# A change to a kernel

A Trainium2 kernel in raw Bass. Each change is traced through the code before it is run; then its result is given, and at the end why.

## The inputs

From the reference program:

~~~python
D_MODEL = 1024
BATCH = 1
SEQ = 512
DEPTH = 1
DEC_BATCH = 8
DEC_SEQ = 16
PAST_LEN = 256
CHUNK = 64
N_MEM = 256
H_A = 8
HD_A = 128
H_KV = 2
H_IDX = 16
D_IDX = 64
TOPK_MAX = 256
Q_BLOCK = 128
H_G = 4
DK_G = 128
DV_G = 256
GATE_RANK = 16
GATE_TEMP = 16.0
H_M = 4
HD_M = 256
N_GROUPS = 4
E_PER_GROUP = 8
N_EXPERTS = N_GROUPS * E_PER_GROUP
D_EXPERT = 256
TOP_E = 2
MOE_BLOCK = 128
N_BRANCH = 3
EPS = 1e-6
NEG_INF = -1e30
SPLITS = (H_A * HD_A, H_KV * HD_A, H_KV * HD_A,
          H_IDX * D_IDX, D_IDX, H_IDX,
          H_G * DK_G, H_G * DK_G, H_G * DV_G,
          GATE_RANK, H_G * DV_G,
          H_M * HD_M,
          N_BRANCH * D_MODEL)
D_IN = sum(SPLITS)
kernel_name = 'hybrid_stream_dsa_gla_hmoe'
_drawn_inputs = setup_inputs
def setup_inputs(seed: int = 0) -> dict:
    key = jax.random.key(seed)
    ks = iter(jax.random.split(key, 48))
    nrm = lambda shape, scale=1.0: jax.random.normal(next(ks), shape, jnp.float32) * scale
    gain = lambda shape: 1.0 + 0.1 * nrm(shape)
    D = D_MODEL
    return {
        'x_prompt': nrm((BATCH, SEQ, D)),
        'x_sample': nrm((DEC_BATCH, DEC_SEQ, D)),
        'mem_prompt': nrm((BATCH, N_MEM, D)),
        'cache_k': nrm((DEPTH, DEC_BATCH, PAST_LEN, H_KV, HD_A)),
        'cache_v': nrm((DEPTH, DEC_BATCH, PAST_LEN, H_KV, HD_A)),
        'cache_idx_k': nrm((DEPTH, DEC_BATCH, PAST_LEN, D_IDX)),
        'state_gla': nrm((DEPTH, DEC_BATCH, H_G, DK_G, DV_G)),
        'cache_mem_k': nrm((DEPTH, DEC_BATCH, N_MEM, H_M, HD_M)),
        'cache_mem_v': nrm((DEPTH, DEC_BATCH, N_MEM, H_M, HD_M)),
        'attn_norm_g': gain((DEPTH, D)),
        'w_in': nrm((DEPTH, D, D_IN), D ** -0.5),
        'q_norm_g': gain((DEPTH, HD_A)),
        'k_norm_g': gain((DEPTH, HD_A)),
        'idx_k_norm_g': gain((DEPTH, D_IDX)),
        'w_gla_gate_up': nrm((DEPTH, GATE_RANK, H_G * DK_G), GATE_RANK ** -0.5),
        'b_gla_gate_up': nrm((DEPTH, H_G * DK_G), 0.1),
        'gla_out_norm_g': gain((DEPTH, DV_G)),
        'mem_norm_g': gain((DEPTH, D)),
        'w_mem_kv': nrm((DEPTH, D, 2 * H_M * HD_M), D ** -0.5),
        'mem_q_norm_g': gain((DEPTH, HD_M)),
        'mem_k_norm_g': gain((DEPTH, HD_M)),
        'w_branch_a': nrm((DEPTH, H_A * HD_A, D), (H_A * HD_A) ** -0.5),
        'w_branch_g': nrm((DEPTH, H_G * DV_G, D), (H_G * DV_G) ** -0.5),
        'w_branch_m': nrm((DEPTH, H_M * HD_M, D), (H_M * HD_M) ** -0.5),
        'w_out': nrm((DEPTH, D, D), D ** -0.5),
        'ffn_norm_g': gain((DEPTH, D)),
        'w_group_router': nrm((DEPTH, D, N_GROUPS), D ** -0.5),
        'b_group_router': nrm((DEPTH, N_GROUPS), 0.01),
        'w_expert_router': nrm((DEPTH, D, N_EXPERTS), D ** -0.5),
        'b_expert_router': nrm((DEPTH, N_EXPERTS), 0.01),
        'w_exp_gate': nrm((DEPTH, N_EXPERTS, D, D_EXPERT), D ** -0.5),
        'w_exp_up': nrm((DEPTH, N_EXPERTS, D, D_EXPERT), D ** -0.5),
        'w_exp_down': nrm((DEPTH, N_EXPERTS, D_EXPERT, D), D_EXPERT ** -0.5),
    }
def setup_inputs(seed=0):
    import zlib
    import numpy as np
    out = dict(_drawn_inputs(seed))
    spreads = {}
    factors = {}
    for name, (base, spread) in spreads.items():
        noise = np.random.default_rng([zlib.crc32(name.encode()), seed]).standard_normal(out[name].shape)
        drawn = base * np.exp(spread * noise) if base else spread * noise
        out[name] = __import__('jax').numpy.asarray(drawn.astype(out[name].dtype))
    for name, factor in factors.items():
        out[name] = (out[name] * factor).astype(out[name].dtype)
    return out
~~~

## The kernel

This version passes the check below. Parts that the changes do not touch are left out, as marked.

~~~python
from contextlib import ExitStack
import concourse.bass as bass
from concourse import mybir
F32 = mybir.dt.float32
I32 = mybir.dt.int32
U32 = mybir.dt.uint32
ALU = mybir.AluOpType
ACT = mybir.ActivationFunctionType
AX_X = mybir.AxisListType.X
P = 128
BANK = 512
CHUNK = 64
EPS = 1e-6
NEG = -1e30
TAKEN = -3e38
GATE_TEMP = 16.0
TOPK_MAX = 256
def build(nc, a, o):
    _, TP, D = a["x_prompt"].shape
    B, TB, _ = a["x_sample"].shape
    TS = B * TB
    PAST = a["cache_k"].shape[2]
    KV, HD = a["cache_k"].shape[3:]
    DI = a["cache_idx_k"].shape[3]
    M, HM, HDM = a["cache_mem_k"].shape[2:]
    HG, DK, DV = a["state_gla"].shape[2:]
    RANK = a["w_gla_gate_up"].shape[1]
    HA = a["w_branch_a"].shape[1] // HD
    NG = a["w_group_router"].shape[2]
    NE, _, DF = a["w_exp_gate"].shape[1:]
    EPG = NE // NG
    D_IN = a["w_in"].shape[2]
    HI = (D_IN - (HA + 2 * KV) * HD - DI - 2 * HG * DK - 2 * HG * DV - RANK - HM * HDM - 3 * D) // (DI + 1)
    KD = D // P
    T = TP + TS
    NTP = TP // P
    NT = T // P
    NM = M // P
    TOPK_P = min(TOPK_MAX, TP // 4)
    TOPK_S = min(TOPK_MAX, (PAST + TB) // 4)
    GQ = HA // KV
    PB = PAST // P
    KS = PAST + TS
# ... lines 44 to 47 left out
    (C_QA, C_KA, C_VA, C_QI, C_KI, C_WI, C_QG, C_KG, C_VG, C_LR, C_GO, C_QM, C_GB) = offs
# ... lines 49 to 55 left out
    w_in = a["w_in"][0].rearrange("(k p) c -> p k c", p=P)
    w_mem = a["w_mem_kv"][0].rearrange("(k p) c -> p k c", p=P)
    w_out = a["w_out"][0].rearrange("(k p) c -> p k c", p=P)
    w_br = [a["w_branch_" + n][0].rearrange("(k p) c -> p k c", p=P) for n in "gma"]
# ... lines 60 to 65 left out
    with ExitStack() as ctx:
# ... lines 67 to 70 left out
        HTW, MGW, RGW, TWW = KD * (T + M), KD * T, 2 * KD * BANK, 4 * KD * P
# ... lines 72 to 75 left out
        hT = bulk[:, 0:HTW].rearrange("p (k t) -> p k t", k=KD)
        region_m = bulk[:, HTW:HTW + MGW]
        merged = region_m.rearrange("p (k t) -> p k t", k=KD)
        region_r = bulk[:, HTW + MGW:HTW + MGW + RGW]
        ring = [region_r[:, s * KD * BANK:(s + 1) * KD * BANK].rearrange("p (k c) -> p k c", k=KD) for s in range(2)]
        region_t = bulk[:, HTW + MGW + RGW:]
        tw = [region_t[:, s * KD * P:(s + 1) * KD * P].rearrange("p (k c) -> p k c", k=KD) for s in range(4)]
# ... lines 83 to 86 left out
        arena = sb("arena", 80 * 256)
        def cut(region, kib, words):
            w0 = int(kib * 256)
            return region[:, w0:w0 + words]
        work_w = [(t + 1) * P for t in range(NTP)] + [KS]
        work_all = sb("work_all", sum(work_w))
        work = [work_all[:, sum(work_w[:t]):sum(work_w[:t + 1])] for t in range(NT)]
        mix = sb("mix", 4 * T)
        sg = [mix[:, q * T:(q + 1) * T] for q in range(2)]
        prod = [mix[:, (2 + q) * T:(3 + q) * T] for q in range(2)]
# ... lines 97 to 99 left out
        ident, cum_p, suf_p, cum_s, suf_s, before, ones, other, tri = (cst[:, n * P:(n + 1) * P] for n in range(9))
# ... lines 101 to 124 left out
        ps = [ctx.enter_context(nc.psum_tensor(f"ps{n}", [P, BANK], F32)) for n in range(8)]
# ... lines 126 to 139 left out
        goT = cut(arena, 20, KD * T).rearrange("p (k t) -> p k t", k=KD)
        vg = cut(arena, 40, NT * HG * DV).rearrange("p (t c) -> p t c", t=NT)
        la = cut(arena, 60, NT * HG * DK).rearrange("p (t c) -> p t c", t=NT)
        glrT = cut(arena, 70, T)
# ... lines 144 to 152 left out
        state_s = [cut((region_r, region_t)[b % 2], 4 * (b // 2), HG * DV).rearrange("p (h v) -> p h v", h=HG) for b in range(B)]
        kdm = [la[:, NTP, :], mix[:, 2 * HG * DV:2 * HG * DV + BANK]]
        on = mix[:, HG * DV:2 * HG * DV]
        mv = cut(arena, 0, NM * D).rearrange("p (m c) -> p m c", m=NM)
        mkT = cut(arena, 8, KD * M).rearrange("p (k m) -> p k m", k=KD)
        qmT = cut(arena, 16, KD * T).rearrange("p (k t) -> p k t", k=KD)
        pmT = cut(arena, 36, NM * HM * TP).rearrange("p (m h t) -> p m h t", m=NM, h=HM)
        mkn = cut(arena, 56, NM * D).rearrange("p (m c) -> p m c", m=NM)
        zq = cut(arena, 52, 2 * KD * TS).rearrange("p (e x y t) -> p e x y t", e=2, x=KD, y=B // 2)
        pm = [cut(arena, 60, HM * M), mix[:, 0:HM * M]]
        om_s = mix[:, HM * M:2 * HM * M]
        kmT = [cut(region_r, 16 + 8 * n, KD * M).rearrange("p (k m) -> p k m", k=KD) for n in range(2)]
        kvb = [x.rearrange("p (m c) -> p m c", m=NM) for x in (cut(arena, 64, NM * D), cut(arena, 72, NM * D),
                                                               cut(region_r, 0, NM * D), cut(region_r, 8, NM * D))]
        vlate = [x.rearrange("p (m c) -> p m c", m=NM) for x in (cut(arena, 8, NM * D), cut(region_r, 16, NM * D),
                                                                 cut(region_r, 24, NM * D))]
        qaT = cut(arena, 0, KD * T).rearrange("p (k t) -> p k t", k=KD)
        kT = cut(arena, 20, KV * T).rearrange("p (k t) -> p k t", k=KV)
        va = cut(arena, 25, NT * KV * HD).rearrange("p (t c) -> p t c", t=NT)
        kn = cut(arena, 30, NT * KV * HD).rearrange("p (t c) -> p t c", t=NT)
        kc = cut(arena, 35, B * PB * KV * HD).rearrange("p (b s c) -> p b s c", b=B, s=PB)
        kcT = cut(arena, 51, B * KV * PAST).rearrange("p (b k s) -> p b k s", b=B, k=KV)
        paT = [cut(arena, 51 + 8 * n, 4 * BANK).rearrange("p (s h t) -> p s h t", s=4, h=GQ) for n in range(2)]
# ... lines 176 to 182 stand in the diff
        h2T = cut(arena, 60, KD * T).rearrange("p (k t) -> p k t", k=KD)
        g_ffn = tw[0].rearrange("p k c -> p (k c)")
        NR = NG + NE
        w_rt = tw[1].rearrange("p k c -> p (k c)")[:, 0:KD * NR].rearrange("p (k c) -> p k c", k=KD)
        b_rt = tw[2].rearrange("p k c -> p (k c)")[:, 0:NR]
        rti = sb("rti", 64, I32)
# ... lines 189 to 207 left out
        hs = [cut(arena, 4 * n, D) for n in range(3)]
# ... lines 209 to 212 left out
        ysl = [cut(arena, 46 + 4 * n, D) for n in range(2)]
        yg = [[cut(bulk, 8 * t + 4 * j, D) for j in range(2)] for t in range(NT)]
        x_in = [sem(f"x_in{t}") for t in range(3)]
        ring_in = [sem(f"ring_in{s}") for s in range(2)]
        tw_in = [sem(f"tw_in{s}") for s in range(4)]
# ... lines 218 to 225 left out
        t_full = [sem(f"t_full{s}") for s in range(4)]
# ... lines 227 to 233 left out
        sq_ok, qn_ok, qT_full, qT_ok, kv_ok = (sem(n) for n in ("sq_ok", "qn_ok", "qT_full", "qT_ok", "kv_ok"))
# ... lines 235 to 246 left out
        sg_ok = [sem(f"sg_ok{q}") for q in range(2)]
        m_prod = [sem(f"m_prod{q}") for q in range(2)]
        merged_ok = sem("merged_ok")
# ... lines 250 to 262 left out
        lg_full, lg_ok, pr_ok, prn_ok, prT_full, prT_ok, oa_full, oa_ok = (
            sem(n) for n in ("lg_full", "lg_ok", "pr_ok", "prn_ok", "prT_full", "prT_ok", "oa_full", "oa_ok"))
# ... lines 265 to 282 left out
        plan("vg", w_in, C_VG, HG * DV // BANK, every)
        plan("mk", w_mem, 0, D // BANK, mems)
        plan("mv", w_mem, D, D // BANK, mems)
        plan("qm", w_in, C_QM, HM * HDM // BANK, every)
        plan("kv", w_in, C_KA, 1, every)
        plan("qa", w_in, C_QA, HA * HD // BANK, every)
        plan("out", w_out, 0, D // BANK, every)
        NORMED = ("mk", "qm", "kv", "qa")
        index = {kind: [n for n, it in enumerate(items) if it[0] == kind] for kind in ("vg", "mk", "mv", "qm", "kv", "qa", "out")}
# ... lines 292 to 297 left out
        def item_out(n):
            if n in normed:
                return qn_ok, normed.index(n) + 1
            if n in by_act:
                return n_free_act, by_act.index(n) + 1
            return x1_ok, index["out"].index(n) + 1
        def normed_before(kind):
            return normed.index(index[kind][-1]) + 1
        U_QI, U_QK, U_GO, U_MERGE = 1, 3, 5, [7, 11, 15]
        rows_in, ROWS_IN = tw_in[0:3], 16 * (U_MERGE[2] + 3)
        yg_in = st_in + kvb_in[0:2]
        YG_IN = [16 * B // 2, 16 * B // 2, 0] + [16 * 4, 16 * 3]
        def v_tile(b):
            if 4 <= b < 7:
                return vlate[b - 4], vlate_in[b - 4], 16
            return (kvb[0], kvb_in[0], 16 * 4) if b == 7 else (kvb[b], kvb_in[b], 16 * 3)
        def k_group(n):
            return (kmA_ok, n // 2 + 1) if n % 2 == 0 else (kmD_ok, KMD + n // 2 + 1)
# ... lines 316 to 321 stand in the diff
            return [(e, 2 * pp + q, 2 * hp + j) for j in range(2) for q in range(2)]
        def oT_bank(n):
            return {NT - 2: (6, 7), NT - 1: (0, 2)}.get(n, (0, 1))
        def o_part(n, h):
            return ps[3 + (2 * n + h // 2 + 2) % 3][:, (h % 2) * DV:(h % 2 + 1) * DV]
        block = ctx.enter_context(nc.Block())
        @block.sync
        def _(sp):
# ... lines 330 to 333 left out
            sp.dma_start(wsm[:, :, 0:DI + HI], w_in[:, :, C_KI:C_KI + DI + HI]).then_inc(wsm_in, 16)
            sp.dma_start(wsm[:, :, DI + HI:], w_in[:, :, C_LR:C_LR + RANK]).then_inc(wsm_in, 16)
            def narrow_job(col, u):
                with sp.Fori(0, 2) as i:
                    for s in range(4):
                        at = sp.snap(i * (4 * P) + (col + s * P))
                        sp.wait_ge(t_full[s], i + u)
                        sp.dma_start(tw[s], w_in[:, :, bass.ds(at, P)]).then_inc(tw_in[s], 16)
            def merge_job(br, u):
                with sp.Fori(0, 4) as i:
                    for q in range(2):
                        sp.wait_ge(t_full[2 * q + 1], i + u)
                        sp.dma_start(tw[2 * q + 1], w_br[br][:, :, bass.ds(i * (2 * P) + q * P, P)]).then_inc(tw_in[2 * q + 1], 16)
                        sp.wait_ge(t_full[2 * q], i + u)
                        sp.dma_start(tw[2 * q], w_in[:, :, bass.ds(i * (2 * P) + (C_GB + BR_GATE[br] * D + q * P), P)])\
                          .then_inc(tw_in[2 * q], 16)
            def wide_fill(f):
                if f >= 2:
                    sp.wait_ge(n_full, last_item[f - 2] + 1)
                src, col = fills[f]
                sp.dma_start(ring[f % 2], src[:, :, col:col + BANK]).then_inc(ring_in[f % 2], 16)
            narrow_job(C_QI, U_QI)
            wide_fill(0)
            wide_fill(1)
# ... lines 358 to 363 left out
                    sp.dma_start(o["state_s"][0, b].rearrange("h k v -> k h v"), state_s[b]).then_inc(st_out[e], 16)
            sp.wait_ge(st_out[1], 16 * B // 2)
            merge_job(0, U_MERGE[0])
            sp.wait_ge(st_out[0], 16 * B // 2)
            for f in range(2, 8):
                wide_fill(f)
# ... lines 370 to 378 stand in the diff
            sp.dma_start(w_rt[:, :, 0:NG], a["w_group_router"][0].rearrange("(p k) g -> p k g", p=P)).then_inc(rtw_in, 16)
            sp.dma_start(w_rt[:, :, NG:NR], a["w_expert_router"][0].rearrange("(p k) g -> p k g", p=P)).then_inc(rtw_in, 16)
            sp.dma_start(b_rt[:, 0:NG], a["b_group_router"].partition_broadcast(P)).then_inc(rtw_in, 16)
            sp.dma_start(b_rt[:, NG:NR], a["b_expert_router"].partition_broadcast(P)).then_inc(rtw_in, 16)
            def load_gate_up(e):
# ... lines 384 to 424 left out
        def _(pe):
            mm, tr = nc.tensor.matmul, nc.tensor.transpose
            for s in range(4):
                pe.sem_inc(t_full[s], 1)
            pe.wait_ge(const_ok, N_IDENT)
            for t in range(NT + NM):
                pe.wait_ge(xn_ok, t + 1)
                for h in range(2):
# ... lines 433 to 435 left out
                    for k in range(4):
                        last = tr(ps[n % 2][:, k * P:(k + 1) * P], xt[:, t, (4 * h + k) * P:(4 * h + k + 1) * P], ident)
# ... lines 438 to 441 left out
            for t in range(NT):
                if t >= 2:
                    pe.wait_ge(kid_ok, t - 1)
                for k in range(KD):
                    last = mm(ps[2 + t % 2][:, 0:DI + HI], hT[:, k, t * P:(t + 1) * P], wsm[:, k, 0:DI + HI],
                              start=k == 0, stop=k == KD - 1)
                last.then_inc(kiw_full, 1)
            for k in range(KD):
                mm(ps[4][0:RANK, 0:TP], wsm[:, k, DI + HI:], hT[:, k, 0:TP], start=k == 0, stop=k == KD - 1)
            for k in range(KD):
                last = mm(ps[5][0:RANK, 0:TS], wsm[:, k, DI + HI:], hT[:, k, TP:T], start=k == 0, stop=k == KD - 1)
            last.then_inc(glr_full, 1)
            pe.wait_ge(kid_ok, NT)
            for t in range(NT):
                last = tr(ps[6 + t // 4][:, (t % 4) * P:(t % 4 + 1) * P], kid[:, t, :], ident)
            last.then_inc(kidT_full, 1)
            def narrow_job(u):
                with pe.Fori(0, 2) as i:
                    for s in range(4):
                        b = 2 * (s % 2)
                        pe.wait_ge(tw_in[s], i * 16 + u * 16)
                        if s >= 2:
                            pe.wait_ge(t_free[s - 2], i + (u + 1))
                        else:
                            pe.wait_ge(t_free[s + 2], i + u)
                        for k in range(KD):
                            mm(ps[b][:, 0:TP], tw[s][:, k, :], hT[:, k, 0:TP], start=k == 0, stop=k == KD - 1)
# ... lines 469 to 475 stand in the diff
                    for k in range(KD):
                        mm(ps[4 * q + 1][:, 0:TP], tw[2 * q][:, k, :], hT[:, k, 0:TP], start=k == 0, stop=k == KD - 1)
                        last = mm(ps[4 * q + 3][:, 0:TS], tw[2 * q][:, k, :], hT[:, k, TP:T],
                                  start=k == 0, stop=k == KD - 1)
                    last.then_inc(t_full[2 * q], 1)
                    if type(i) is int and q == 0:
                        if before_branch is not None:
                            before_branch()
                        pe.wait_ge(*ready)
                    pe.wait_ge(tw_in[2 * q + 1], i * 16 + u * 16)
                    for k in range(KD):
                        mm(ps[4 * q][:, 0:TP], tw[2 * q + 1][:, k, :], src[:, k, 0:TP], start=k == 0, stop=k == KD - 1)
                        last = mm(ps[4 * q + 2][:, 0:TS], tw[2 * q + 1][:, k, :], src[:, k, TP:T],
                                  start=k == 0, stop=k == KD - 1)
                    last.then_inc(t_full[2 * q + 1], 1)
                for q in range(2):
                    block_step(0, q)
# ... lines 493 to 498 stand in the diff
                src = {"mk": mkn[:, t % NM, c * BANK:(c + 1) * BANK], "kv": kn[:, t, :]}.get(kind, qn[j % 2])
                pe.wait_ge(qn_ok, j + 1)
                if j >= 2:
                    pe.wait_ge(qT_ok, j - 1)
                for k in range(KV if kind == "kv" else 4):
                    last = tr(ps[6 + j % 2][:, k * P:(k + 1) * P], src[:, k * P:(k + 1) * P], ident)
                last.then_inc(qT_full, 1)
            def project(kinds, hooks={}, before_last=None):
                lag = None
                for n, (kind, f, t, c) in enumerate(items):
                    if kind not in kinds:
                        continue
                    if n in hooks:
                        hooks[n]()
                    lhs, tok = (merged, t * P) if kind == "out" else (hT, t * P + T * (kind in ("mk", "mv")))
                    if f != items[n - 1][1] or n == 0:
                        pe.wait_ge(ring_in[f % 2], 16 * (f // 2 + 1))
                    if n >= 2:
                        pe.wait_ge(*item_out(n - 2))
                    for k in range(KD):
                        last = mm(ps[4 + n % 2][:, :], lhs[:, k, tok:tok + P], ring[f % 2][:, k, :],
                                  start=k == 0, stop=k == KD - 1)
                    last.then_inc(n_full, 1)
                    if lag is not None:
                        item_transposes(lag)
                    lag = n if n in normed else None
                if lag is not None and before_last is not None:
                    before_last()
                if lag is not None:
                    item_transposes(lag)
# ... lines 529 to 673 left out
            pe.wait_ge(n_free_act, len(index["vg"]))
# ... lines 675 to 692 left out
            for q in range(2):
                pe.wait_ge(m_prod[q], 4 + 1)
# ... lines 695 to 720 left out
            def cache_logits(b):
# ... lines 722 to 724 left out
                if b == 0:
                    pe.wait_ge(qT_ok, normed_before("qm"))
# ... lines 727 to 746 left out
            project(("mk", "mv", "qm"), before_last=lambda: cache_transposes(0))
            pe.wait_ge(qT_ok, normed_before("qm") - 4)
            pe.wait_ge(qn_ok, normed_before("qm"))
# ... lines 750 to 764 left out
            for x in range(KD):
                last = tr(ps[6 + x // 4][:, (x % 4) * P:(x % 4 + 1) * P], pm[0][:, x * P:(x + 1) * P], ident)
# ... lines 767 to 773 left out
                mem_values(n)
            pe.wait_ge(os_ok, OS + 2)
            for x in range(KD):
                last = tr(ps[6 + x // 4][:, (x % 4) * P:(x % 4 + 1) * P], om_s[:, x * P:(x + 1) * P], ident)
            last.then_inc(osT_full, 1)
            pe.wait_ge(om_ok, KD)
# ... lines 780 to 789 stand in the diff
                    for s in range(PB):
                        last = tr(ps[b % 2][:, (k * PB + s) * P:(k * PB + s + 1) * P], kc[:, b, s, k * P:(k + 1) * P], ident)
                last.then_inc(kcT_full, 1)
            pe.wait_ge(kcT_ok, B)
# ... lines 794 to 800 stand in the diff
                    last.then_inc(lsT_full, 1)
            pe.wait_ge(lsT_ok, KV * PB)
            pe.wait_ge(vc_in, 16 * B)
            def attend_transposes(n):
                j, h = n // HA, n % HA
# ... lines 806 to 815 stand in the diff
                    return
# ... lines 817 to 825 stand in the diff
                        last = mm(dst[:, :], va[:, s, k * P:(k + 1) * P], pT[:, s, :, :], start=s == 0, stop=s == nb - 1)
                else:
                    mm(dst[:, :], va[:, NTP, k * P:(k + 1) * P], pT[:, PB, :, :], start=True, stop=False)
                    out = dst[:, :].rearrange("p (h t) -> p h t", h=GQ)
                    for b in range(B):
                        for s in range(PB):
                            last = mm(out[:, :, b * TB:(b + 1) * TB], kc[:, b, s, k * P:(k + 1) * P],
                                      pT[:, s, :, b * TB:(b + 1) * TB], start=False, stop=(b, s) == (B - 1, PB - 1))
                last.then_inc(oa_full, 1)
            n = 0
# ... lines 836 to 844 stand in the diff
                        for s in range(PB):
# ... lines 846 to 861 stand in the diff
            project(("out",))
            n = 0
            for t in range(NT):
                pe.wait_ge(h2_ok, t + 1)
                for h in range(2):
                    if n >= 2:
                        pe.wait_ge(h2T_ok, n - 1)
                    for k in range(4):
                        last = tr(ps[n % 2][:, k * P:(k + 1) * P], h2[:, t, (4 * h + k) * P:(4 * h + k + 1) * P], ident)
# ... lines 871 to 965 left out
        def _(act):
# ... lines 967 to 975 left out
            for n in range(2 * (NT + NM)):
                act.wait_ge(xT_full, n + 1)
                t, h = n // 2, n % 2
                go(hT[:, 4 * h:4 * h + 4, t * P:(t + 1) * P], ps[n % 2][:, :].rearrange("p (k t) -> p k t", k=4),
                   ACT.Copy).then_inc(hT_ok, 1)
# ... lines 981 to 987 left out
            go(glrT[0:RANK, 0:TP], ps[4][0:RANK, 0:TP], ACT.Copy)
            go(glrT[0:RANK, TP:T], ps[5][0:RANK, 0:TS], ACT.Copy).then_inc(glr_ok, 1)
            act.wait_ge(kidT_full, 1)
            go(kiT[:, 0:TP], ps[6][:, :], ACT.Copy)
            go(kiT[:, TP:T], ps[7][:, 0:TS], ACT.Copy).then_inc(kiT_ok, 1)
            def narrow_out(dst, func, u):
                with act.Fori(0, 2) as i:
                    for s in range(4):
                        b = 2 * (s % 2)
                        act.wait_ge(t_full[s], i + (u + 1))
                        go(dst[:, bass.ds(i * 4 + s, 1), 0:TP], ps[b][:, 0:TP].unsqueeze(1), func)
                        go(dst[:, bass.ds(i * 4 + s, 1), TP:T], ps[b + 1][:, 0:TS].unsqueeze(1), func).then_inc(t_free[s], 1)
            def gates(u, m):
                with act.Fori(0, 4) as i:
                    for q in range(2):
                        act.wait_ge(m_prod[q], i + (4 * m + 1))
# ... lines 1004 to 1009 stand in the diff
                act.wait_ge(qT_full, j + 1)
                src = ps[6 + j % 2][:, :].rearrange("p (k t) -> p k t", t=P)
                tok = slice(t * P, (t + 1) * P)
                if kind == "mk":
                    last = go(mkT[:, 4 * c:4 * c + 4, tok], src, ACT.Copy)
                elif kind == "kv":
                    last = go(kT[:, :, tok], src[:, 0:KV, :], ACT.Copy)
                elif kind == "qa":
                    last = go(qaT[:, 4 * c:4 * c + 4, tok], src, ACT.Copy, scale=gcol_q)
                elif t < NTP:
                    for d in range(2):
                        last = go(qmT[:, 4 * c + d:4 * c + 4:2, tok], src[:, d::2, :], ACT.Copy, scale=gcol_qm[:, d:d + 1])
                else:
                    act.wait_ge(zq_ok, ZQ + 1)
                    for d in range(2):
                        for e in range(2):
                            half = slice(e * TB, (e + 1) * TB)
                            last = go(zq[:, e, 4 * c + d:4 * c + 4:2, :, half],
                                      src[:, d::2, :].rearrange("p k (y t) -> p k y t", t=2 * TB)[:, :, :, half],
                                      ACT.Copy, scale=gcol_qm[:, d:d + 1])
                last.then_inc(qT_ok, 1)
            def project_out(kinds, hooks={}, before_last=None):
                lag = None
                for n, (kind, f, t, c) in enumerate(items):
# ... lines 1034 to 1038 left out
                    src = ps[4 + n % 2]
                    if n in by_act:
                        dst = (vg if kind == "vg" else mv)[:, t, c * BANK:(c + 1) * BANK]
                        go(dst, src[:, :], ACT.Copy).then_inc(n_free_act, 1)
                    else:
# ... lines 1044 to 1049 left out
                        go(sq[j % 2][:, 0:w], src[:, 0:w], ACT.Square).then_inc(sq_ok, 1)
# ... lines 1051 to 1067 left out
            for g in range(4):
                act.wait_ge(ciT_full, g + 1)
                go(ciT[:, 2 * g:2 * g + 2, :], ps[g % 2][:, :].rearrange("p (b s) -> p b s", b=2), ACT.Copy).then_inc(ciT_ok, 1)
            for g in range(4):
                act.wait_ge(ciT_full, 4 + g + 1)
                go(wB[:, 4 * g:4 * g + 4, :], ps[2 + g % 2][:, :].rearrange("p (h t) -> p h t", h=4), ACT.Copy).then_inc(ciT_ok, 1)
# ... lines 1074 to 1076 left out
            go(zabs, zabs, ACT.Exp, scale=-1.0).then_inc(act_step, 1)
            act.wait_ge(act_step, 1)
            go(zabs, zabs, ACT.Ln, bias=1.0).then_inc(act_step, 1)
            def decayed(n):
# ... lines 1081 to 1088 left out
                go(enb, ps[0][:, :].rearrange("p (h t) -> p h t", h=HG), ACT.Exp, scale=-1.0).then_inc(eb_ok, 1)
                act.wait_ge(suf_full, n + 1)
                go(kdf, ps[1][:, :].rearrange("p (h t) -> p h t", h=HG), ACT.Exp).then_inc(kdf_ok, 1)
# ... lines 1092 to 1120 left out
            for q in range(2):
                act.wait_ge(m_prod[q], 4 + 1)
            def cache_transposed(b):
                if b >= 2:
                    act.wait_ge(lms_full, LMS + b - 1)
                for g in (0, 2):
                    n = 4 * b + g
                    act.wait_ge(kmT_full, n + 1)
                    go(kmT[b % 2][:, 2 * g:2 * g + 2, :], ps[n % 2][:, :].rearrange("p (k m) -> p k m", k=2), ACT.Copy)                        .then_inc(kmA_ok, 1)
# ... lines 1130 to 1144 left out
            def mem_valued(n):
                act.wait_ge(om_full, n + 1)
                go(qmT[:, n, 0:TP], ps[om_bank[n % 4]][:, :], ACT.Copy).then_inc(om_ok, 1)
# ... lines 1148 to 1158 left out
            for e in range(2):
                half = slice(e * TB, (e + 1) * TB)
                last = go(zq[:, e, 0:4, :, half], ps[6][:, :].rearrange("p (x y t) -> p x y t", x=4, t=2 * TB)[:, :, :, half], ACT.Copy)
# ... lines 1162 to 1165 left out
            go(om_s[:, 0:BANK], ps[2][:, :], ACT.Copy).then_inc(os_ok, 1)
# ... lines 1167 to 1169 left out
            for d in range(2):
                last = go(qmT[:, d::2, TP:TP + 2 * 32].rearrange("p h (y t) -> p h y t", t=32),
                          ps[6][:, :].rearrange("p (y d h t) -> p d h y t", y=2, d=2, h=HM)[:, d], ACT.Copy)
            last.then_inc(osT_ok, 1)
            gates(U_MERGE[1], 1)
            for q in range(2):
                act.wait_ge(m_prod[q], 8 + 1)
            project_out(("kv", "qa"))
            for b in range(B):
                act.wait_ge(kcT_full, b + 1)
# ... lines 1180 to 1193 stand in the diff
                act.wait_ge(lg_ok, n + 1)
                if n >= 3:
                    act.wait_ge(prT_full, n - 2)
                go(pr[n % 3][:, 0:w], lg[n % 3][:, 0:w], ACT.Exp, bias=nmx[:, n % 4:n % 4 + 1], scale=HD ** -0.5,
# ... lines 1198 to 1206 stand in the diff
            n = 0
            for t in range(NT):
                for h in range(2):
                    act.wait_ge(h2T_full, n + 1)
                    go(h2T[:, 4 * h:4 * h + 4, t * P:(t + 1) * P], ps[n % 2][:, :].rearrange("p (k t) -> p k t", k=4),
                       ACT.Copy).then_inc(h2T_ok, 1)
                    n += 1
            act.wait_ge(rt_step, 1)
            go(ge5, gs5, ACT.Exp).then_inc(act_step, 1)
            act.wait_ge(rt_step, 3)
            go(rs5[7], rs5[6], ACT.Exp).then_inc(act_step, 1)
            def rows_out(s, at, w):
                for g in range(2):
                    act.wait_ge(hsT_full, at + g)
                    go(hsT[s][:, 4 * g:4 * g + 4, 0:w], ps[g][:, :].rearrange("p (k t) -> p k t", k=4)[:, :, 0:w], ACT.Copy)\
# ... lines 1222 to 1225 left out
            def hid_out(s, at, w):
                act.wait_ge(hidT_full, at)
                go(hidT[s][:, :, 0:w], ps[4 + s][:, 0:DF].rearrange("p (f t) -> p f t", f=NF)[:, :, 0:w], ACT.Copy).then_inc(hidT_ok, 1)
# ... lines 1229 to 1243 left out
        def _(dve):
            v = nc.vector
            steps = [0]
            def link(ins):
                steps[0] += 1
                ins.then_inc(dve_step, 1)
                dve.wait_ge(dve_step, steps[0])
# ... lines 1251 to 1259 left out
            for q in range(2):
                dve.sem_inc(m_prod[q], 1)
# ... lines 1262 to 1272 left out
            for t in range(NT):
                dve.wait_ge(kiss_ok, t + 1)
                rstd(rsk[:, t:t + 1], ssk[:, t:t + 1], DI)
                src = ps[2 + t % 2]
# ... lines 1277 to 1279 left out
                v.tensor_scalar(wi[:, t, :], src[:, DI:DI + HI], HI ** -0.5 * DI ** -0.5, None, ALU.mult).then_inc(kid_ok, 1)
# ... lines 1281 to 1304 left out
            for b in range(B):
# ... lines 1306 to 1308 left out
                for s in range(PB):
                    for par in range(2):
                        h8 = slice(par * HI // 2, (par + 1) * HI // 2)
                        src = ps[2 * (b % 2) + par][:, s * HI * TB // 2:(s + 1) * HI * TB // 2]
# ... lines 1313 to 1320 left out
            v.tensor_copy(work[NTP][:, 0:PAST], ps[2][:, 0:PAST]).then_inc(scs_ok, 1)
# ... lines 1322 to 1373 left out
            def updated(n):
# ... lines 1375 to 1378 left out
                for h in range(HG):
                    src = ps[6 + h // 2][:, (h % 2) * DV:(h % 2 + 1) * DV]
# ... lines 1381 to 1412 left out
            def merge(u, m):
                with dve.Fori(0, 4) as i:
                    for q in range(2):
                        dve.wait_ge(sg_ok[q], i + (4 * m + 1))
                        dve.wait_ge(t_full[2 * q + 1], i + (u + 1))
                        sum_ = merged[:, bass.ds(i * 2 + q, 1), :]
                        dst = prod[q].unsqueeze(1) if m else sum_
                        v.tensor_tensor(dst[:, :, 0:TP], sg[q][:, 0:TP].unsqueeze(1), ps[4 * q][:, 0:TP].unsqueeze(1), ALU.mult)
                        v.tensor_tensor(dst[:, :, TP:T], sg[q][:, TP:T].unsqueeze(1), ps[4 * q + 2][:, 0:TS].unsqueeze(1), ALU.mult)\
                            .then_inc(m_prod[q], 1)
                        if m:
                            dve.wait_ge(m_prod[q], i + (4 * m + 2))
                            v.tensor_tensor(sum_, sum_, prod[q].unsqueeze(1), ALU.add).then_inc(merged_ok, 1)
# ... lines 1426 to 1493 left out
            for d in range(2):
                last = v.tensor_copy(qmT[:, d::2, TP + 2 * 32:T].rearrange("p h (y t) -> p h y t", t=32),
                                     ps[7][:, :].rearrange("p (y d h t) -> p d h y t", y=2, d=2, h=HM)[:, d])
            last.then_inc(osT_ok, 1)
            merge(U_MERGE[1], 1)
            project_norm(("kv", "qa"))
            def attend_max(n):
                t = s_tiles[n // HA]
# ... lines 1502 to 1514 stand in the diff
                w = work_w[s_tiles[n // HA]]
                if n + 1 < NT * HA:
                    attend_max(n + 1)
                dve.wait_ge(pr_ok, n + 1)
                link(v.reciprocal(rsm[:, n % 4:n % 4 + 1], sm[:, n % 4:n % 4 + 1]))
                v.tensor_scalar(pr[n % 3][:, 0:w], pr[n % 3][:, 0:w], rsm[:, n % 4:n % 4 + 1], None, ALU.mult).then_inc(prn_ok, 1)
# ... lines 1521 to 1527 stand in the diff
                _, f, t, c = items[n]
                dve.wait_ge(n_full, n + 1)
                v.tensor_tensor(x1[:, t, c * BANK:(c + 1) * BANK], ps[4 + n % 2][:, :], xr[:, t, c * BANK:(c + 1) * BANK], ALU.add)\
                    .then_inc(x1_ok, 1)
            dve.wait_ge(rtw_in, 80)
            dve.wait_ge(ssf_ok, NT)
            rstd(rsf[:, 0:NT], ssf[:, 0:NT], D)
# ... lines 1535 to 1539 left out
            def first_index(out, x, top, w):
                c = r_tmp[:, :, 0:w]
                link(v.tensor_tensor(c, x, per(top, w), ALU.not_equal))
                link(v.scalar_tensor_tensor(c, c, 1000.0, iota_e[:, :, 0:w], ALU.mult, ALU.add))
                link(v.tensor_reduce(out, c, AX_X, ALU.min))
            dve.wait_ge(rt_full, 1)
            link(v.tensor_tensor(lt, ps[2][:, 0:NT * NR].rearrange("p (t c) -> p t c", t=NT),
                                 b_rt.unsqueeze(1).to_broadcast([P, NT, NR]), ALU.add))
# ... lines 1548 to 1553 left out
            link(v.scalar_tensor_tensor(elm, r_tmp, NEG, lt[:, :, NG:NR], ALU.mult, ALU.add))
# ... lines 1555 to 1557 left out
            link(v.scalar_tensor_tensor(elm, hot0, 3 * NEG, elm, ALU.mult, ALU.add))
# ... lines 1559 to 1561 left out
            v.tensor_tensor(hot_both, hot0, hot1, ALU.add).then_inc(rt_step, 1)
# ... lines 1563 to 1627 left out
        def _(pool):
# ... lines 1629 to 1681 left out
            def states_in(e):
                if e:
                    for s in range(4):
                        pool.wait_ge(t_full[s], U_MERGE[0])
# ... lines 1686 to 1689 left out
            def decayed_k(n):
# ... lines 1691 to 1693 left out
                if t == NTP:
                    pool.wait_ge(qem_ok, 1)
                    pool.wait_ge(qe_ok, 1)
                    src = qe[0].rearrange("p h (y e t) -> p h y e t", y=B // 2, e=2)
# ... lines 1698 to 1722 left out
            pool.wait_ge(qn_ok, normed_before("mk"))
            for m in range(NM):
                g.dma_start(o["mk_p"][0, 0].rearrange("(m p) h d -> m p (h d)", p=P)[m], mkn[:, m, :]).then_inc(mem_out, 16)
            pool.wait_ge(qT_full, normed_before("mk"))
# ... lines 1727 to 1731 left out
            for b in range(4, 2 * B):
# ... lines 1733 to 1742 left out
                else:
                    dst, landed, _ = v_tile(b - B)
                    cached("cache_mem_v", b - B, dst, landed)
            for s in range(4):
                pool.wait_ge(t_full[s], U_MERGE[1] + 4)
            for b in range(B):
                g.dma_start(kc[:, b, :, :], a["cache_k"][0, b].rearrange("(s p) k d -> p s (k d)", p=P)).then_inc(kc_in, 16)
            pool.wait_ge(qn_ok, normed_before("kv"))
            for src, dp, ds in ((kn, "k_p", "k_s"), (va, "v_p", "v_s")):
                g.dma_start(o[dp][0, 0].rearrange("(t p) k d -> p t (k d)", p=P), src[:, 0:NTP, :]).then_inc(kv_out, 16)
                g.dma_start(o[ds][0].rearrange("b t k d -> (b t) (k d)"), src[:, NTP, :]).then_inc(kv_out, 16)
# ... lines 1754 to 1756 left out
            for s in range(4):
                pool.wait_ge(t_full[s], U_MERGE[2] + 4)
# ... lines 1759 to 1799 left out
def kernel(**inputs):
# ... lines 1801 to 1804 left out
    depth, db, past, kv, hd = arrays["cache_k"].shape
    _, tp, _ = arrays["x_prompt"].shape
    _, tb, _ = arrays["x_sample"].shape
# ... lines 1808 to 1822 left out
~~~

## The check

Each version is built for the chip and then run in the instruction-level simulator with its race detector on. The run must end, and the outputs must be finite and agree with the reference within bounds. A version can fail by a data race, a semaphore race, a deadlock, NaN or inf, wrong values, a read of memory that it has not written, or a refusal by the build. The simulator fills memory that was never written with NaN and refuses most reads of bytes that still belong to an earlier tile.

## Change 1, to the kernel above

~~~diff
--- before.py
+++ after.py
@@ -176,7 +176,7 @@
         lsT = cut(arena, 67, KV * PB * BANK).rearrange("p (k s h t) -> p k s h t", k=KV, s=PB, h=GQ)
         lg = [mix[:, q * BANK:(q + 1) * BANK] for q in range(3)]
         pr = [mix[:, (3 + q) * BANK:(4 + q) * BANK] for q in range(2)] + [cut(arena, 75, BANK)]
-        lg_bank, prT_bank = (0, 1, 6), (2, 3, 7)
+        gexp = [cut(region_r, 2.5 * n, T) if n < 6 else cut(arena, 67 + 2.5 * (n - 6), T) for n in range(KD)]
         xr = cut(arena, 0, NT * D).rearrange("p (t d) -> p t d", t=NT)
         x1 = cut(arena, 20, NT * D).rearrange("p (t d) -> p t d", t=NT)
         h2 = cut(arena, 40, NT * D).rearrange("p (t d) -> p t d", t=NT)
@@ -316,6 +316,8 @@
         BR_GATE = [1, 2, 0]
         s_tiles = [NT - 1] + list(range(NTP))
         om_bank = (0, 1, 4, 5)
+        steps_by = [12 + n + 1 + n // 5 + 1 for n in range(NT * HA)]
+        gated_after = [min(n for n in range(NT * HA) if steps_by[n] >= KD * (g + 1)) for g in range(KD - 1)]
         gla_tiles = [NTP] + list(range(NTP))
         def round_of(r):
             e, hp, pp = 1 - r // 4, r // 2 % 2, r % 2
@@ -370,9 +372,19 @@
             merge_job(1, U_MERGE[1])
             for f in range(8, 11):
                 wide_fill(f)
-            merge_job(2, U_MERGE[2])
-            for f in range(11, 13):
-                wide_fill(f)
+            for n in range(KD):
+                s = n % 4
+                sp.wait_ge(t_full[s], U_MERGE[2] + n // 4)
+                c = C_GB + BR_GATE[2] * D + n * P
+                sp.dma_start(tw[s], w_in[:, :, c:c + P]).then_inc(tw_in[s], 16)
+            wide_fill(11)
+            for n in range(KD):
+                s = n % 4
+                sp.wait_ge(t_full[s], U_MERGE[2] + 2 + n // 4)
+                sp.dma_start(tw[s], w_br[2][:, :, n * P:(n + 1) * P]).then_inc(tw_in[s], 16)
+            for q in range(2):
+                sp.wait_ge(m_prod[q], 4 * 2 + 1 + 3)
+            wide_fill(12)
             for s in range(4):
                 sp.wait_ge(t_full[s], U_MERGE[2] + 4)
             sp.dma_start(g_ffn, a["ffn_norm_g"].partition_broadcast(P)).then_inc(rtw_in, 16)
@@ -469,7 +481,7 @@
                             last = mm(ps[b + 1][:, 0:TS], tw[s][:, k, :], hT[:, k, TP:T], start=k == 0, stop=k == KD - 1)
                         last.then_inc(t_full[s], 1)
             def merge_job(u, m, ready, before_branch=None):
-                src = (goT, qmT, qaT)[m]
+                src = (goT, qmT)[m]
                 def block_step(i, q):
                     pe.wait_ge(m_prod[q], i + (4 * m + 1))
                     pe.wait_ge(tw_in[2 * q], i * 16 + u * 16)
@@ -493,6 +505,27 @@
                 with pe.Fori(0, 3) as i:
                     for q in range(2):
                         block_step(pe.snap(i + 1), q)
+            def gate_steps():
+                for n in range(KD):
+                    s, bank, small = n % 4, ps[7 - n % 2], ps[5][:, (n % 2) * TS:(n % 2 + 1) * TS]
+                    pe.wait_ge(tw_in[s], 16 * (U_MERGE[2] + n // 4))
+                    if n >= 2:
+                        pe.wait_ge(sg_ok[n % 2], 8 + n // 2)
+                    for k in range(KD):
+                        mm(bank[:, 0:TP], tw[s][:, k, :], hT[:, k, 0:TP], start=k == 0, stop=k == KD - 1)
+                        last = mm(small, tw[s][:, k, :], hT[:, k, TP:T], start=k == 0, stop=k == KD - 1)
+                        if k == KD - 1:
+                            last.then_inc(t_full[s], 1)
+                        yield
+            def branch_a():
+                for n in range(KD):
+                    s, q = n % 4, n % 2
+                    pe.wait_ge(m_prod[q], 4 * 2 + 1 + n // 2)
+                    pe.wait_ge(tw_in[s], 16 * (U_MERGE[2] + 2 + n // 4))
+                    for k in range(KD):
+                        mm(ps[4 * q][:, 0:TP], tw[s][:, k, :], qaT[:, k, 0:TP], start=k == 0, stop=k == KD - 1)
+                        last = mm(ps[4 * q + 2][:, 0:TS], tw[s][:, k, :], qaT[:, k, TP:T], start=k == 0, stop=k == KD - 1)
+                    last.then_inc(t_full[s], 1)
             def item_transposes(n):
                 kind, _, t, c = items[n]
                 j = normed.index(n)
@@ -780,10 +813,16 @@
             merge_job(U_MERGE[1], 1, (osT_ok, OSTK + 2))
             for q in range(2):
                 pe.wait_ge(m_prod[q], 8 + 1)
-            project(("kv", "qa"))
+            gates = gate_steps()
+            def first_gates():
+                pe.wait_ge(qT_ok, normed_before("qa") - 1)
+                for n in range(4):
+                    next(gates)
+            project(("kv", "qa"), before_last=first_gates)
             pe.wait_ge(qT_ok, normed_before("qa"))
             pe.wait_ge(kc_in, 16 * B)
             for b in range(B):
+                next(gates)
                 if b >= 2:
                     pe.wait_ge(kcT_ok, b - 1)
                 for k in range(KV):
@@ -794,7 +833,7 @@
             for k in range(KV):
                 for s in range(PB):
                     n = k * PB + s
-                    dst = ps[2 + n][:, :].rearrange("p (h t) -> p h t", h=GQ)
+                    dst = ps[(2, 3, 4, 0)[n]][:, :].rearrange("p (h t) -> p h t", h=GQ)
                     for b in range(B):
                         last = mm(dst[:, :, b * TB:(b + 1) * TB], kcT[:, b, k, s * P:(s + 1) * P],
                                   qaT[:, k * GQ:(k + 1) * GQ, TP + b * TB:TP + (b + 1) * TB], start=True, stop=True)
@@ -806,10 +845,10 @@
                 t = s_tiles[j]
                 nb = work_w[t] // P
                 pe.wait_ge(prn_ok, n + 1)
-                if n >= 3:
-                    pe.wait_ge(prT_ok, n - 2)
+                if n >= 2:
+                    pe.wait_ge(prT_ok, n - 1)
                 for s in range(nb):
-                    last = tr(ps[prT_bank[n % 3]][:, s * P:(s + 1) * P], pr[n % 3][:, s * P:(s + 1) * P], ident)
+                    last = tr(ps[2 + n % 2][:, s * P:(s + 1) * P], pr[n % 3][:, s * P:(s + 1) * P], ident)
                 last.then_inc(prT_full, 1)
             def attend_values(n):
                 if n % GQ < GQ - 1:
@@ -817,9 +856,9 @@
                 t, k, w = s_tiles[n // HA], n % HA // GQ, n // GQ
                 nb = work_w[t] // P
                 pe.wait_ge(prT_ok, n + 1)
-                if w >= 2:
-                    pe.wait_ge(oa_ok, w - 1)
-                dst = ps[4 + w % 2]
+                if w:
+                    pe.wait_ge(oa_ok, w)
+                dst = ps[4]
                 pT = paT[w % 2]
                 if t < NTP:
                     for s in range(nb):
@@ -836,9 +875,9 @@
             for j, t in enumerate(s_tiles):
                 for h in range(HA):
                     k = h // GQ
-                    dst = ps[lg_bank[n % 3]]
-                    if n >= 3:
-                        pe.wait_ge(lg_ok, n - 2)
+                    dst = ps[n % 2]
+                    if n >= 2:
+                        pe.wait_ge(lg_ok, n - 1)
                     if t < NTP:
                         last = mm(dst[:, 0:work_w[t]], qaT[:, h, t * P:(t + 1) * P], kT[:, k, 0:work_w[t]], start=True, stop=True)
                     else:
@@ -846,16 +885,22 @@
                             tr(dst[:, s * P:(s + 1) * P], lsT[:, k, s, h % GQ, :], ident)
                         last = mm(dst[:, PAST:KS], qaT[:, h, TP:T], kT[:, k, TP:T], start=True, stop=True)
                     last.then_inc(lg_full, 1)
+                    for _ in range(1 + (n % 5 < 1)):
+                        next(gates)
                     if n >= 3:
                         attend_values(n - 3)
                     if n >= 2:
                         attend_transposes(n - 2)
                     n += 1
             attend_transposes(n - 2)
+            next(gates)
             attend_transposes(n - 1)
+            next(gates)
             attend_values(n - 1)
-            pe.wait_ge(oa_ok, NT * KV - 1)
-            merge_job(U_MERGE[2], 2, (oa_ok, NT * KV))
+            for _ in gates:
+                pass
+            pe.wait_ge(oa_ok, NT * KV)
+            branch_a()
             for q in range(2):
                 pe.wait_ge(m_prod[q], 12 + 1)
             pe.wait_ge(merged_ok, 16)
@@ -1004,6 +1049,10 @@
                         act.wait_ge(t_full[2 * q], i + (u + 1))
                         go(sg[q][:, 0:TP], ps[4 * q + 1][:, 0:TP], ACT.Sigmoid)
                         go(sg[q][:, TP:T], ps[4 * q + 3][:, 0:TS], ACT.Sigmoid).then_inc(sg_ok[q], 1)
+            def gate_exp(n):
+                act.wait_ge(t_full[n % 4], U_MERGE[2] + 1 + n // 4)
+                go(gexp[n][:, 0:TP], ps[7 - n % 2][:, 0:TP], ACT.Exp, scale=-1.0)
+                go(gexp[n][:, TP:T], ps[5][:, (n % 2) * TS:(n % 2 + 1) * TS], ACT.Exp, scale=-1.0).then_inc(sg_ok[n % 2], 1)
             def item_transposed(n):
                 kind, _, t, c = items[n]
                 j = normed.index(n)
@@ -1180,14 +1229,14 @@
                 go(kcT[:, b, :, :], ps[b % 2][:, :].rearrange("p (k s) -> p k s", k=KV), ACT.Copy).then_inc(kcT_ok, 1)
             for n in range(KV * PB):
                 act.wait_ge(lsT_full, n + 1)
-                go(lsT[:, n // PB, n % PB, :, :], ps[2 + n][:, :].rearrange("p (h t) -> p h t", h=GQ), ACT.Copy)\
+                go(lsT[:, n // PB, n % PB, :, :], ps[(2, 3, 4, 0)[n]][:, :].rearrange("p (h t) -> p h t", h=GQ), ACT.Copy)\
                     .then_inc(lsT_ok, 1)
             def attend_transposed(n):
                 nb, w = work_w[s_tiles[n // HA]] // P, n // GQ
                 act.wait_ge(prT_full, n + 1)
                 if w >= 2:
                     act.wait_ge(oa_full, w - 1)
-                go(paT[w % 2][:, 0:nb, n % GQ, :], ps[prT_bank[n % 3]][:, 0:nb * P].rearrange("p (s t) -> p s t", t=P), ACT.Copy)\
+                go(paT[w % 2][:, 0:nb, n % GQ, :], ps[2 + n % 2][:, 0:nb * P].rearrange("p (s t) -> p s t", t=P), ACT.Copy)\
                     .then_inc(prT_ok, 1)
             for n in range(NT * HA):
                 w = work_w[s_tiles[n // HA]]
@@ -1198,9 +1247,11 @@
                    accum_out=sm[:, n % 4:n % 4 + 1]).then_inc(pr_ok, 1)
                 if n >= 2:
                     attend_transposed(n - 2)
+                if n in gated_after:
+                    gate_exp(gated_after.index(n))
             for n in (NT * HA - 2, NT * HA - 1):
                 attend_transposed(n)
-            gates(U_MERGE[2], 2)
+            gate_exp(KD - 1)
             act.wait_ge(x1_ok, 2 * NT)
             for t in range(NT):
                 go(h2[:, t, :], x1[:, t, :], ACT.Square, accum_out=ssf[:, t:t + 1]).then_inc(ssf_ok, 1)
@@ -1502,13 +1553,13 @@
                 dve.wait_ge(lg_full, n + 1)
                 if n >= 3:
                     dve.wait_ge(pr_ok, n - 2)
-                link(v.tensor_tensor_reduce(lg[n % 3][:, 0:work_w[t]], ps[lg_bank[n % 3]][:, 0:work_w[t]], work[t], 1.0, TAKEN,
+                link(v.tensor_tensor_reduce(lg[n % 3][:, 0:work_w[t]], ps[n % 2][:, 0:work_w[t]], work[t], 1.0, TAKEN,
                                             ALU.add, ALU.max, mx[:, n % 4:n % 4 + 1]))
                 v.tensor_scalar(nmx[:, n % 4:n % 4 + 1], mx[:, n % 4:n % 4 + 1], -HD ** -0.5, None, ALU.mult).then_inc(lg_ok, 1)
             def attend_out(w):
                 t, k = s_tiles[w // KV], w % KV
                 dve.wait_ge(oa_full, w + 1)
-                v.tensor_copy(qaT[:, k * GQ:(k + 1) * GQ, t * P:(t + 1) * P], ps[4 + w % 2][:, :].rearrange("p (h t) -> p h t", h=GQ))\
+                v.tensor_copy(qaT[:, k * GQ:(k + 1) * GQ, t * P:(t + 1) * P], ps[4][:, :].rearrange("p (h t) -> p h t", h=GQ))\
                     .then_inc(oa_ok, 1)
             attend_max(0)
             for n in range(NT * HA):
@@ -1521,7 +1572,16 @@
                 if n >= GQ and n % GQ == 2:
                     attend_out(n // GQ - 1)
             attend_out(NT * KV - 1)
-            merge(U_MERGE[2], 2)
+            for n in range(KD):
+                s, q = n % 4, n % 2
+                dve.wait_ge(sg_ok[q], 8 + n // 2 + 1)
+                link(v.tensor_scalar(gexp[n], gexp[n], 1.0, None, ALU.add))
+                link(v.reciprocal(gexp[n], gexp[n]))
+                dve.wait_ge(t_full[s], U_MERGE[2] + 3 + n // 4)
+                v.tensor_tensor(prod[q][:, 0:TP], gexp[n][:, 0:TP], ps[4 * q][:, 0:TP], ALU.mult)
+                v.tensor_tensor(prod[q][:, TP:T], gexp[n][:, TP:T], ps[4 * q + 2][:, 0:TS], ALU.mult).then_inc(m_prod[q], 1)
+                dve.wait_ge(m_prod[q], 4 * 2 + 2 + n // 2)
+                v.tensor_tensor(merged[:, n, :], merged[:, n, :], prod[q], ALU.add).then_inc(merged_ok, 1)
             dve.wait_ge(kv_out, 64)
             dve.wait_ge(xr_in, 64)
             for n in index["out"]:
~~~

### Trace

1. Hunks, in diff order.
   - Views: `lg_bank`/`prT_bank` go. `gexp[0..5]` lie in `region_r` at 2.5 KiB steps, and `gexp[6..7]` lie in the arena at 67 and 69.5 KiB.
   - Tables: `steps_by` and `gated_after`.
   - SP queue: `merge_job(2)` becomes eight gate loads, fill 11, eight branch loads, two `m_prod` waits and fill 12.
   - PE: `merge_job` keeps two sources. `gate_steps` (ps7/ps6/ps5) and `branch_a` (ps0/2/4/6) are new.
   - PE: `first_gates` is hooked into project, with one gate step per cache batch.
   - PE: the lsT banks become (2,3,4,0), the transposes use ps2/3, the values use ps4 and the logits use ps0/1. The remaining gate steps are spread through attention.
   - ACT: `gate_exp`, new banks, and the final `gates` call replaced.
   - DVE: new banks and an open-coded merge with reciprocal.

2. Spaces. T = 640 words is 2.5 KiB, so `gexp[0..5]` fill region_r 0 to 15 KiB, inside ring slot 0 (16 KiB). Could fill 10 (qa, slot 0) still be in use when `gate_exp(0)` writes there? `gate_exp` waits `t_full[0]` >= 16, which PE raises at gate step 8, after every qa matmul. Fill 12 reuses slot 0 after `sp.wait_ge(m_prod[q], 4 * 2 + 1 + 3)` = 12. `m_prod` starts at 1 and stands at 9 after two merges, so 12 means products n = 0..5 are done. That line closes it. `gexp[6..7]` cover arena 67 to 72, over lsT (67 to 75). lsT is last read by PE for heads n = 0..7, and gate 6 finishes at n = 35.

3. Counts for tw. `t_full[s]` is 15 on entry. Gate n raises it to 16 + n//4, and branch n to 18 + n//4. ACT waits 16 + n//4, and DVE waits `U_MERGE[2] + 3 + n // 4` = 18 + n//4. The loads wait 15 + n//4 and 17 + n//4. `tw_in` is 16·14 on entry, and PE waits 16·(15 + n//4) and 16·(17 + n//4). The total is 16·18, which matches `ROWS_IN`. `merged_ok` gains 8 again and reaches 16. All agree.

4. Schedule arithmetic. Four steps run in `first_gates` and eight in the cache loop. Then `1 + (n % 5 < 1)` per head gives 12 + (n+1) + (n//5+1). `gated_after` = 0, 2, 9, 15, 22, 29, 35, all distinct. At n = 39 the total is 60. Two more `next` calls give 62, and the closing `for _ in gates` takes the last two of 64. No StopIteration can arise early.

5. Deadlock? Gate 2 begins at step 17, in head n = 3, and needs `sg_ok[0]` >= 9. `sg_ok` is 8 after two merges, and `gate_exp(0)` runs on ACT after head 0, whose inputs PE issued earlier. Gate 4 begins at step 33 (n = 16) and needs `gate_exp(2)`, which follows ACT head 9. Gate 7 begins at step 57 (n = 36) and needs `gate_exp(5)`, after ACT head 29. `attend_values(7)` (w = 1) needs `oa_ok` >= 1, given by DVE at head 6 after `attend_values(3)`, which PE issues at n = 6. The last, w = 9, needs `attend_out(8)` at DVE head 38, after PE's n = 38. No cycle is found.

6. Banks at the start. Items number 43 before "out", so the last qa item is n = 42 in ps4, and n = 41 is in ps5. There are 29 normed items, so `normed_before("qa") - 1` = 28. That means j = 0..27 are copied, so ps5 (item 41) and ps7 (j = 27) are free for gate 0. Gate 1 uses ps6, which held j = 28, and PE has then passed `pe.wait_ge(qT_ok, normed_before("qa"))`. lsT in ps0 follows `kcT_ok` = B, and in ps4 it follows `qT_ok` 29. These close.

7. Rotation of two banks. Logits n in `ps[n % 2]` wait `lg_ok` >= n - 1, which covers the read of n - 2. Transposes wait `prT_ok` >= n - 1, again n - 2. Values in ps4 wait `oa_ok` >= w, which is every earlier copy. The waits fit the new depths.

8. The shared bank ps5. Gates n and n+1 put their small parts in columns 0:128 and 128:256 of one bank. Their accumulation groups are not open together, since gate n ends before n+1 starts, and the start flag clears bits rather than data. But what keeps PE's writes for n+1 away from ACT's read for n? The only guard is `if n >= 2: pe.wait_ge(sg_ok[n % 2], 8 + n // 2)`, which concerns gate n - 2. Gate 1 runs steps 9 to 16, through the cache loop and heads 0 to 2. `gate_exp(0)` reads `ps[5][:, 0:128]` after ACT head 0. Nothing orders them. The Trainium skill's PSUM page says that two engines on one bank × quadrant collide even at disjoint columns, and that the guard must be by bank. This is a bank conflict that the printed semaphores permit.

9. Hand-over to `branch_a`. Gate 7 is odd, so it sits in ps6 (`ps[7 - n % 2]`). ACT reads it in `gate_exp(KD - 1)`: `ps[7 - n % 2][:, 0:TP]`. Branch n = 1 has q = 1 and writes `ps[4 * q + 2][:, 0:TS]`, which is ps6 columns 0:128, the very bytes being read. Is there a wait between?
   - `pe.wait_ge(m_prod[q], 4 * 2 + 1 + n // 2)` asks for 9, already true after merge 1.
   - `tw_in[1]` depends on SP's wait for `t_full[1]` >= 17, a PE increment from gate 5.
   - `pe.wait_ge(oa_ok, NT * KV)` comes from DVE's `attend_out(9)`, which needs only `oa_full` 10.
   - `prT_ok` 40 comes from ACT before `gate_exp(7)`.
   - No PE wait on `sg_ok[1]` reaching 12 exists; the last, for gate 7, asked for 11.

   So the read of gate 7 and the write of branch 1 are unordered. Branch 0's sixteen matmuls give some delay, but a delay is no order.

10. Remaining accesses. Branch 0 in ps0 and ps2 follows the logits and transpose reads through `prn_ok` and `prT_ok`. Branch 1 in ps4 follows `oa_ok` 10. Branch n >= 2 waits the product of n - 2. `prod` overlaps lg and pr in `mix`, yet DVE reaches it after `oa_full` 10, behind the last transposes. The DVE in-place add and reciprocal on SBUF use `link` between them, and `prod` is read only after its `m_prod` wait. 1/(1 + exp(-x)) equals the sigmoid, so values hold if the order holds.

11. Weighing. Counts, spaces and progress close. Two unordered pairs remain: the ps5 bank shared by successive gates (met first, from gate 1) and the same-byte overlap in ps6 between `gate_exp(7)` and `branch_a` n = 1. The second needs no bank rule at all, because a read and a write of the same columns have no semaphore path between them. A race detector is expected to report a data race before any wrong value appears.

Verdict before the run: it fails with a data race (chance of passing: 7 in 100).

### Result

The version failed with a data race.

~~~text
PsumBankConflict: PSUM bank conflict (core 0): Activation READ(ps5) and the earlier PE WRITE(ps5) both use PSUM bank 5, partitions 0-31, and nothing orders them: the earlier instruction is PE instruction #2299 and engine Activation is only synchronized with PE instructions through #2290.
Prior Instruction I-2907 :  PE Matmult out=[dt.float32@ps5_set+128:[[512, 128], [1, 128]]] in=[dt.float32@bulk_set+5888:[[24576, 128], [1, 128]], dt.float32@bulk_set+22272:[[24576, 128], [1, 128]]] start_tensor_calc=False stop_tensor_calc=False tile_size=(128, 128) tile_position=(0, 0) 
Current Instruction I-5777 : ACT Activation out=[dt.float32@bulk_set+12800:[[24576, 128], [1, 128]]] in=[dt.float32@ps5_set:[[512, 128], [1, 128]], 0, -1, 0] func=ActivationFunctionType.Exp  update:S[sg_ok0]++1
~~~

## Trying a fix

Step 8 found this fault: I-5777 is `gate_exp(0)` reading ps5, and PE #2299 (I-2907) is gate 1 at ps5+128; Activation had followed PE only through #2290. Step 9's ps6 overlap is the same slip. The repair tried here orders successive gates and places `gate_exp(0)` before gate 1.

~~~diff
--- before.py
+++ after.py
@@ -510,6 +510,6 @@
                     s, bank, small = n % 4, ps[7 - n % 2], ps[5][:, (n % 2) * TS:(n % 2 + 1) * TS]
                     pe.wait_ge(tw_in[s], 16 * (U_MERGE[2] + n // 4))
-                    if n >= 2:
-                        pe.wait_ge(sg_ok[n % 2], 8 + n // 2)
+                    if n:
+                        pe.wait_ge(sg_ok[(n - 1) % 2], 9 + (n - 1) // 2)
                     for k in range(KD):
                         mm(bank[:, 0:TP], tw[s][:, k, :], hT[:, k, 0:TP], start=k == 0, stop=k == KD - 1)
@@ -901,4 +901,5 @@
                 pass
             pe.wait_ge(oa_ok, NT * KV)
+            pe.wait_ge(sg_ok[1], 8 + KD // 2)
             branch_a()
             for q in range(2):
@@ -1228,4 +1229,6 @@
                 act.wait_ge(kcT_full, b + 1)
                 go(kcT[:, b, :, :], ps[b % 2][:, :].rearrange("p (k s) -> p k s", k=KV), ACT.Copy).then_inc(kcT_ok, 1)
+                if b == 3:
+                    gate_exp(0)
             for n in range(KV * PB):
                 act.wait_ge(lsT_full, n + 1)
@@ -1248,5 +1251,5 @@
                 if n >= 2:
                     attend_transposed(n - 2)
-                if n in gated_after:
+                if n in gated_after[1:]:
                     gate_exp(gated_after.index(n))
             for n in (NT * HA - 2, NT * HA - 1):
~~~

Each gate now waits for its predecessor's last read, and `branch_a` waits for the eighth. The new risk is deadlock. Gate 0 ends at b = 3, so its read precedes gate 1 at b = 4. Gates 2 to 7 start at heads 3, 10, 16, 23, 30 and 36, each one head after the ACT head holding the earlier read, whose transposes PE has issued. The counts 9 to 12 fit; a left-out line could still hide a fault. Chance of passing: 86 in 100.

The patched version passed the check.

The run confirms that the four hunks together pass; it tests none alone, and the patched version was not run on a chip. The patch cures the ps5 fault and adds more order than needed: a gate's large matmuls in ps6 or ps7 lose their overlap with the previous gate's read, and branch 0 waits for the read of gate 7, though branch 1 is the first that writes its bank. By the printed code, a wait placed before each gate's first small matmul and before branch 1 would order the same pairs. Because `gate_steps` alternates large and small matmuls, that would free only the first large matmul of a gate unless the small ones are issued last.

## Why change 1 failed

The PSUM page of the Trainium skill decides it: the conflict unit is bank × quadrant, so disjoint columns do not help. The replaced merge gave each q its own bank, `ps[4 * q + 3]`, for the small part.

By that page the fault is real on a chip: if the accesses coincide, the chip raises `PSUM_COLLISION` and the colliding read mostly returns wrong data (not run).

The trace in hindsight. Step 8 decided it, and its account of the guard that covers only gate n - 2 holds. Recounted: `steps_by` is 14 + n + n//5, so 16 at n = 2, 33 at n = 16, 57 at n = 36 and 60 at n = 39. Step 6 leans on the left-out `plan` and norm lines for the order of earlier items.

Step 9's overlap in ps6 is not in the message, and no run showed it by itself. It stands in the code: PE's last wait on `sg_ok[1]` asks for 11. The patched version closes it with `pe.wait_ge(sg_ok[1], 8 + KD // 2)`, which asks for 12.

To carry over. When a change packs two alternating results into separate columns of one PSUM bank, on the same quadrants, and one engine writes them while another reads them, check that the write of each result is ordered after the read of the one just before it, since a wait for two results back guards only the columns and not the bank. At the hand-over to the next phase, check too that the last read of each reused bank is ordered before the next phase's first write to it.
